# A change to a kernel

A Trainium2 kernel in Tile. Each change is traced through the code before it is run; then its result is given, and at the end why.

## The inputs

From the reference program:

~~~python
D_MODEL = 1024
BATCH = 1
SEQ = 512
DEPTH = 1
MOBA_HEADS = 8
HEAD_DIM = 64
MOBA_WIDTH = MOBA_HEADS * HEAD_DIM
MOBA_BLOCK = 256
MOBA_TOPK = 3
MOBA_Q_CHUNK = 32
ROPE_THETA = 500000.0
ROPE_DIM = HEAD_DIM // 4
RWKV_HEADS = 8
RWKV_WIDTH = RWKV_HEADS * HEAD_DIM
RWKV_DECAY_LORA = 64
RWKV_AAA_LORA = 64
RWKV_GATE_LORA = 128
RWKV_SHIFT_WIDTH = 3 * RWKV_WIDTH + RWKV_DECAY_LORA + RWKV_AAA_LORA + RWKV_GATE_LORA
GN_EPS = 64e-5
IN_SIZES = (MOBA_WIDTH, MOBA_WIDTH, MOBA_WIDTH, RWKV_SHIFT_WIDTH, 2 * D_MODEL)
IN_WIDTH = sum(IN_SIZES)
PEER_HEADS = 8
PEER_NKEYS = 128
PEER_EXPERTS = PEER_NKEYS * PEER_NKEYS
PEER_QDIM = 256
PEER_HALF = PEER_QDIM // 2
PEER_TOPK = 16
PEER_CHUNK = 128
RMS_EPS = 1e-6
NEG_INF = -1e30
kernel_name = 'hybrid_moba_rwkv7_peer_adaln'
~~~

The reference program's inputs, by name, type and shape:

~~~text
x: float32 [1, 512, 1024]
c: float32 [1, 1024]
positions: int32 [1, 512]
w_ada: float32 [1, 1024, 6144]
b_ada: float32 [1, 6144]
norm1_g: float32 [1, 1024]
w_in: float32 [1, 1024, 5376]
q_norm_g: float32 [1, 64]
k_norm_g: float32 [1, 64]
rwkv_mu: float32 [1, 1792]
rwkv_w0: float32 [1, 512]
rwkv_w2: float32 [1, 64, 512]
rwkv_a0: float32 [1, 512]
rwkv_a2: float32 [1, 64, 512]
rwkv_g2: float32 [1, 128, 512]
rwkv_k_k: float32 [1, 512]
rwkv_k_a: float32 [1, 512]
rwkv_r_k: float32 [1, 8, 64]
rwkv_ln_g: float32 [1, 512]
rwkv_ln_b: float32 [1, 512]
w_proj_moba: float32 [1, 512, 1024]
w_proj_rwkv: float32 [1, 512, 1024]
w_out: float32 [1, 1024, 1024]
norm2_g: float32 [1, 1024]
peer_wq: float32 [1, 1024, 2048]
peer_subkeys: float32 [1, 8, 2, 128, 128]
peer_u: float32 [1, 16384, 1024]
peer_v: float32 [1, 16384, 1024]
~~~

## The kernel

This version passes the check below. Parts that the changes do not touch are left out, as marked.

~~~python
import math
from contextlib import ExitStack
import numpy as np
import concourse.bass as bass
import concourse.tile as tile
from concourse import mybir
from concourse._compat import with_exitstack
F32 = mybir.dt.float32
F32R = mybir.dt.float32r
I32 = mybir.dt.int32
U32 = mybir.dt.uint32
I8 = mybir.dt.int8
AF = mybir.ActivationFunctionType
ALU = mybir.AluOpType
AX = mybir.AxisListType
PSUM = bass.MemoryType.PSUM
DRAM = bass.MemoryType.DRAM
D, S = 1024, 512
KAPPA = math.exp(-0.5)
NB2 = 16
NXS = 16
NKV = 12
NAT = 5
NPP = 4
NWF = 3
NCAND = 50
LAG = 66
NSP = 50
HP = 3000
NWM = 3
FR = 1.3
N0 = 120
NS = 30
NS0 = 30
PK = (5, 7)
DKD = 2
NI = 27
NO = 16
NT0 = 10
G0 = 0
G1 = 6
GP = "DDA"
E0 = 14
DR = 2.0
EQD = (1,)
KG = 7
GQ = 0.75
B0 = 6
GV = (1, 1, 3)
NST = 32
NQ = 4
NTD = 384
CB = {"c": 0, "b_ada": 8, "norm1_g": 56, "norm2_g": 64, "mu": 72, "w0": 86, "a0": 90,
      "k_k": 94, "k_a": 98, "r_k": 102, "ln_g": 106, "ln_b": 110}
NCOL = 114
@with_exitstack
def kernel_body(ctx: ExitStack, tc: tile.TileContext, A):
    nc = tc.nc
    PE, ACT, DVE, POOL, SP = nc.tensor, nc.scalar, nc.vector, nc.gpsimd, nc.sync
    con0 = ctx.enter_context(tc.tile_pool(name="con0", bufs=1))
    sm = ctx.enter_context(tc.tile_pool(name="sm", bufs=3))
    dr = ctx.enter_context(tc.tile_pool(name="dr", bufs=1, space=DRAM))
    wp = ctx.enter_context(tc.tile_pool(name="wp", bufs=2))
    pmm = ctx.enter_context(tc.tile_pool(name="pmm", bufs=2, space=PSUM))
    at = ctx.enter_context(tc.tile_pool(name="at", bufs=1))
    bx = ctx.enter_context(tc.tile_pool(name="bx", bufs=1))
    kvs = ctx.enter_context(ExitStack())
    kvp = kvs.enter_context(tc.tile_pool(name="kvp", bufs=1))
    pats = ctx.enter_context(ExitStack())
    pat = pats.enter_context(tc.tile_pool(name="pat", bufs=3, space=PSUM))
    ph1 = ctx.enter_context(ExitStack())
    b2 = ph1.enter_context(tc.tile_pool(name="b2", bufs=1))
    pfss = ctx.enter_context(ExitStack())
    pfs = pfss.enter_context(tc.tile_pool(name="pfs", bufs=1, space=PSUM))
    con = ph1.enter_context(tc.tile_pool(name="con", bufs=1, side="right"))
    def mmtile():
        return pmm.tile([128, 512], F32, name="mm")
    def rwtile():
        return prw.tile([128, 512], F32, name="rwp")
    def attile():
        return pat.tile([128, 512], F32, name="atp")
    def half(name, n=512, dt=F32):
        return b2.tile([128, n], dt, name=name, tag="b2", bufs=NB2)
    def xhalf(name, dt=F32R):
        return bx.tile([128, 512], dt, name=name, tag="xs", bufs=NXS)
    def kvhalf(name, dt=F32):
        return kvp.tile([128, 512], dt, name=name, tag="kv", bufs=NKV)
    def ahalf(name, n=512, dt=F32):
        return at.tile([128, n], dt, name=name, tag="at", bufs=NAT)
    def v4(t):
        return t.rearrange("p (a t) -> p a t", a=4)
    def v2(t):
        return t.rearrange("p (a t) -> p a t", a=2)
    def half4(name):
        return v4(half(name))
    def bc3(ap, n):
        return ap.rearrange("p (a o) -> p a o", o=1).broadcast_to([128, ap.shape[1], n])
    def bcm(ap, n):
        return ap.rearrange("p (o a) -> p o a", o=1).broadcast_to([128, n, ap.shape[1]])
    def follow(i, after):
        if after is not None:
            tc.add_manual_dep(i.ins, after.ins.name,
                              mybir.DependencyInfo(mybir.DependencyClass.NoSync, mybir.DependencyReason.DATA), reason="pace")
    last_mod = None
    def cdma(t, src, eng=SP):
        follow(eng.dma_start(t, src), last_mod)
    def cload(pool, name, key, shape, eng=SP):
        t = pool.tile(shape, F32, name=name)
        cdma(t, A[key], eng)
        return t
    scr = con.tile([128, D], F32, name="scr")
    scp = pfs.tile([128, D], F32, name="scp")
    ones = con0.tile([128, 129], F32, name="ones")
    POOL.memset(ones, 1.0)
    crow = wp.tile([128, D], F32, name="crow", tag="wf", bufs=NWF)
    ACT.dma_start(crow[0:1], bass.AP(tensor=A["c"].tensor, offset=A["c"].offset, ap=[[0, 1], [1, D]]))
    sgc = wp.tile([128, D], F32, name="sgc", tag="wf", bufs=NWF)
    for i in range(2):
        cs = slice(i * 512, (i + 1) * 512)
        ps = mmtile()
        PE.matmul(ps, ones[0:1, 0:128], crow[0:1, cs], start=True, stop=True)
        ACT.activation(sgc[:, cs], ps, AF.Tanh, scale=0.5)
        DVE.scalar_tensor_tensor(scp[:, cs], sgc[:, cs], 1.0, ps, op0=ALU.add, op1=ALU.mult)
    cols = cload(con0, "cols", "cols", [128, NCOL], ACT)
    ident = cload(con0, "ident", "k_ident", [128, 128], ACT)
    def col(name, j=0, n=1):
        return cols[:, CB[name] + j:CB[name] + j + n]
    def newton(v, y, t, n=3):
        vi, yi = v.bitcast(I32), y.bitcast(I32)
        DVE.tensor_scalar(yi, vi, 1, None, op0=ALU.logical_shift_right)
        DVE.tensor_scalar(yi, yi, -1, 0x5F3759DF, op0=ALU.mult, op1=ALU.add)
        for _ in range(n):
            DVE.tensor_tensor(t, y, y, op=ALU.mult)
            DVE.scalar_tensor_tensor(t, t, -0.5, v, op0=ALU.mult, op1=ALU.mult)
            i = DVE.scalar_tensor_tensor(y, t, 1.5, y, op0=ALU.add, op1=ALU.mult)
        return i
    modc = con0.tile([128, 6, 8], F32, name="modc")
    s1 = con0.tile([128, 8], F32, name="s1")
    s2 = con0.tile([128, 8], F32, name="s2")
    def mod_col(ci, j, after=None, scr=scr):
        w = con.tile([128, D], F32, name="wmod", bufs=NWM)
        SP.dma_start(w, A["w_ada"][8 * ci + j])
        i = DVE.tensor_tensor_reduce(out=w, in0=w, in1=scr, op0=ALU.mult, op1=ALU.add, scale=0.5, scalar=0.0,
                                 accum_out=modc[:, ci, j:j + 1])
        follow(i, after)
        return i
    def x_tile(hf, j, eng, new):
        t = new("x_", dt=F32)
        eng.dma_start(v2(t), A["x"][hf * 256:(hf + 1) * 256, j * 256:(j + 1) * 256].rearrange("(i p) c -> p i c", i=2))
        return v2(t)
    def to_channels(x, hf, j, raw, ss, share=False):
        for i in range(2):
            sq = at.tile([128, 256], F32, name="sqx", bufs=2)
            if hf == 0:
                ACT.activation(sq, x[:, i], AF.Square, accum_out=ss[:, 2 * hf + i, j:j + 1])
            else:
                DVE.tensor_tensor_reduce(out=sq, in0=x[:, i], in1=x[:, i], op0=ALU.mult, op1=ALU.add, scale=1.0, scalar=0.0,
                                         accum_out=ss[:, 2 * hf + i, j:j + 1])
        ps = attile()
        for k2 in range(2):
            for i in range(2):
                o = (2 * k2 + i) * 128
                PE.transpose(ps[:, o:o + 128], x[:, i, k2 * 128:(k2 + 1) * 128], ident)
        for k2 in range(2):
            (DVE.tensor_copy if hf and share else ACT.copy)(raw(2 * j + k2)[:, hf * 256:(hf + 1) * 256], ps[:, k2 * 256:(k2 + 1) * 256])
    last_rms = [None]
    def rms_rows(ss, rb):
        n = ss.shape[1]
        v, y, t = [sm.tile([128, 4], F32, name=nm)[:, 0:n] for nm in ("vv", "ry", "rt")]
        DVE.tensor_reduce(v, ss, axis=AX.X, op=ALU.add)
        DVE.tensor_scalar(v, v, 1.0 / D, 1e-6, op0=ALU.mult, op1=ALU.add)
        newton(v, y, t)
        dg = ahalf("dg4", n * 128).rearrange("p (a t) -> p a t", a=n)
        last_rms[0] = DVE.tensor_tensor(dg, bcm(ident, n), bc3(y, 128), op=ALU.mult)
        for i in range(n):
            PE.matmul(rb[:, i * 128:(i + 1) * 128], ones[:, 0:128], dg[:, i], start=True, stop=True)
        return rb
    raws = [half("raw") for _ in range(8)]
    raw = raws.__getitem__
    ss = sm.tile([128, 4, 4], F32, name="ss")
    xts = [[x_tile(hf, j, SP, xhalf) for hf in range(2)] for j in range(4)]
    for j in range(4):
        for hf in range(2):
            to_channels(xts[j][hf], hf, j, raw, ss, share=j < 3)
    with tc.high_priority(offset=HP):
        rb_ = rms_rows(ss, attile())
# ... lines 187 to 191 left out
    X = [lambda k, x=x: x[k] for x in Xs]
    FIRST = (12, 13, 4, 5, 6)
    fps, fw = {}, {}
    def first_weights(n):
        ct = FIRST[n]
        w = wp.tile([128, 1024], F32, name="wf", bufs=NWF)
        SP.dma_start(w, A["w_in_c"][ct])
        if n < 2:
            hl = [wp.tile([128, 1024], F32R, name=nm, bufs=2) for nm in ("whi", "wlo")]
# ... lines 201 to 207 left out
        fps[ct] = mmtile() if n < 2 else pfs.tile([128, 512], F32, name="fp") if n == 2 else attile()
        fw[ct] = parts
    b1 = sm.tile([128, 8], F32, name="b1", bufs=1)
# ... lines 211 to 223 left out
        ACT.activation(raw(k), raw(k), AF.Identity, scale=s1[:, k:k + 1], bias=modc[:, 0, k:k + 1])
# ... lines 225 to 233 left out
    prw = ph1.enter_context(tc.tile_pool(name="prw", bufs=3, space=PSUM))
    NEXT = {}
    for ct in (7, 0):
        NEXT[ct] = wp.tile([128, 1024], F32, name="wf", bufs=NWF)
        cdma(NEXT[ct], A["w_in_c"][ct])
    iota = cload(con0, "iota", "k_iota", [128, 128])
    pos = con.tile([128, 4], I32, name="pos")
    cdma(pos, A["positions"])
    ms, mi = [con.tile([128, 512], I8, name=n) for n in ("ms", "mi")]
# ... lines 243 to 253 left out
    wl = con.tile([128, 512], F32, name="wl")
# ... lines 255 to 257 left out
    def rowbc(t, src, n):
        cdma(t, bass.AP(tensor=src.tensor, offset=src.offset, ap=[[0, 128], [1, n]]))
    qkg = con.tile([128, 2, 64], F32, name="qkg")
    rowbc(qkg[:, 0], A["q_norm_g"], 64)
    rowbc(qkg[:, 1], A["k_norm_g"], 64)
    w0h, a0h, kah, omka = [con.tile([128, 4], F32, name=n) for n in ("w0h", "a0h", "kah", "omka")]
# ... lines 264 to 266 left out
    G3 = [con.tile([128, 3, 4, 128], F32, name=f"G3_{i}") for i in range(2)]
    At = [con.tile([128, 512], F32, name=f"At_{i}") for i in range(2)]
    SBD = con.tile([128, 4, 128], F32, name="SBD")
    for t in G3 + At + [SBD]:
        POOL.memset(t, 0.0)
    sincos = con.tile([128, 4, 2, 16], F32, name="sincos")
    def rope_angles(after):
        posf = con.tile([128, 4], F32, name="posf")
        follow(DVE.tensor_copy(posf, pos), after)
        ang = con.tile([128, 4, 8], F32, name="ang")
        for t in range(4):
            DVE.tensor_scalar(ang[:, t], inv8, posf[:, t:t + 1], None, op0=ALU.mult)
        rn = con.tile([128, 4, 8], F32, name="rn")
        MAGIC = 12582912.0
        DVE.tensor_scalar(rn, ang, 1.0 / (2 * math.pi), None, op0=ALU.mult)
        DVE.tensor_scalar(rn, rn, MAGIC, None, op0=ALU.add)
# ... lines 283 to 290 left out
        DVE.tensor_tensor(rn, rn, ang, op=ALU.max)
# ... lines 292 to 295 left out
    gt_d = {ci: dr.tile([128, D], F32, name=f"gt_d{ci}") for ci in (2, 5)}
    def mod_steps():
        for ci in (2, 5, 4, 3):
            for j in range(8):
                mod_col(ci, j, mpace[0])
                yield
            DVE.tensor_tensor(modc[:, ci], modc[:, ci], col("b_ada", 8 * ci, 8), op=ALU.add)
        DVE.scalar_tensor_tensor(s2, modc[:, 4], 1.0, col("norm2_g", 0, 8), op0=ALU.add, op1=ALU.mult)
    mpace = [None]
    msteps = mod_steps()
    def mods(n, after=None):
        mpace[0] = after
        for _ in range(n):
            next(msteps, None)
    def gate_rows(*cis):
        for ci in cis:
            for g in range(2):
                ps = mmtile()
                for k in range(4):
                    dg = at.tile([128, 128], F32, name="dg", bufs=2)
                    DVE.tensor_scalar(dg, ident, modc[:, ci, 4 * g + k:4 * g + k + 1], None, op0=ALU.mult)
                    PE.matmul(ps[:, k * 128:(k + 1) * 128], ones[:, 0:128], dg, start=True, stop=True)
                t = ahalf("gtr")
                ACT.activation(t, ps, AF.Copy, scale=0.5 if ci == 2 else 1.0)
                SP.dma_start(gt_d[ci][:, g * 512:(g + 1) * 512], t)
    chain, filled = [None] * N0, [0.0]
    def cmm(f, *a, **k):
        i = f(*a, **k)
        chain.append(i)
        return i
    def fill(i, n):
        if len(chain) > N0:
            follow(i, chain[min(int(filled[0] * FR), len(chain) - 1)])
            filled[0] += n / 512
        return i
    nsplit = [0]
    nmod, marks = [0], []
    def wload(src):
        w = wp.tile([128, 1024], F32, name="wf", bufs=NWF)
        cdma(w[:, :src.shape[1]], src)
        return w
    def wsplit(src, parts=None, w=None):
        n = src.shape[1]
        w = wload(src) if w is None else w
        hi, lo = parts or [wp.tile([128, 1024], F32R, name=nm, bufs=2) for nm in ("whi", "wlo")]
        ACT.copy(hi[:, :n], w[:, :n])
        nsplit[0] += 1
        eng = DVE if nsplit[0] % 2 else POOL
        eng.tensor_tensor(lo[:, :n], w[:, :n], hi[:, :n].bitcast(F32), op=ALU.subtract)
        return hi, lo
    def w_cm(w, x, k0, nk, n=512):
        hi, lo = w
        ps = mmtile()
        for k in range(nk):
            ks = slice((k0 + k) * 128, (k0 + k + 1) * 128)
            for n, (l, r) in enumerate(((hi, x[0]), (hi, x[1]), (lo, x[0]))):
                i = fill(PE.matmul(ps, l[:, ks], r(k), start=k == 0 and n == 0, stop=k == nk - 1 and n == 2), 512)
        mods(nmod[0], i)
        return ps
    def w_cm_halves(ws, x, nk):
        pss = [mmtile() for _ in range(2)]
        for hf in range(2):
            ts = slice(hf * 256, (hf + 1) * 256)
            for (hi, lo), ps in zip(ws, pss):
                for k in range(nk):
                    ks = slice(k * 128, (k + 1) * 128)
                    for n, (l, r) in enumerate(((hi, x[0]), (hi, x[1]), (lo, x[0]))):
                        PE.matmul(ps[:, ts], l[:, ks], r(k)[:, ts], start=hf == 0 and k == 0 and n == 0, stop=hf == 1 and k == nk - 1 and n == 2)
        return pss
# ... lines 365 to 385 left out
    def hilo(src, hi, lo, eng=None):
        ACT.copy(hi, src)
        (eng or DVE).tensor_tensor(lo, src, hi.bitcast(F32), op=ALU.subtract)
    EN = ("KK", "RR", "Bq", "Kq", "zv", "gl", "bg")
    e_d = {n: dr.tile([128, 4, 512], F32, name=f"e_{n}") for n in EN}
    ee = con.tile([128, 4, 2, 4], F32, name="ee")
    def shifted(ct, out):
        ps = fps.pop(ct) if ct in fps else w_cm(wsplit(A["w_in_c"][ct], w=NEXT.pop(ct, None)), X, 0, 8)
        z = ahalf("z", 516)
        POOL.memset(z[:, 0:1], 0.0)
        ACT.copy(z[:, 1:513], ps)
        dz = ahalf("dz")
        POOL.tensor_tensor(dz, z[:, 0:512], z[:, 1:513], op=ALU.subtract)
        DVE.scalar_tensor_tensor(out, dz, col("mu", ct), z[:, 1:513], op0=ALU.mult, op1=ALU.add)
    def zhalf(name, ct):
        z = half(name)
        shifted(ct, z)
        return z
# ... lines 404 to 414 left out
        ACT.activation(e2, sg, AF.Exp, scale=-0.5 * KAPPA)
        ACT.activation(e3, sg, AF.Exp, scale=0.5 * KAPPA)
# ... lines 417 to 421 left out
        ACT.activation(aa, pa, AF.Tanh, scale=0.5, bias=a0h[:, p:p + 1])
        pg = attile()
        PE.matmul(pg, g2[:, cs], lg, start=True, stop=True)
        ACT.copy(gg, pg)
        ACT.activation(gl, pg, AF.Copy, scale=col("ln_g", p))
# ... lines 427 to 436 left out
        DVE.scalar_tensor_tensor(kk, aa, 1.0, kk, op0=ALU.add, op1=ALU.mult)
        DVE.scalar_tensor_tensor(v4(kk), v4(kk), 0.5, e3[:, :, 1:], op0=ALU.mult, op1=ALU.mult)
        SP.dma_start(e_d["Bq"][:, p], kk)
        ACT.activation(aa, aa, AF.Identity, scale=kah[:, p:p + 1], bias=omka[:, p:p + 1])
        DVE.tensor_tensor(zk, zk, aa, op=ALU.mult)
# ... lines 442 to 448 left out
        ps = attile()
        PE.matmul(ps, bones, tmp, start=True, stop=True)
        zv = zhalf("zv", 8 + p)
        SP.dma_start(e_d["zv"][:, p], zv)
        DVE.tensor_tensor(tmp, ps, zv, op=ALU.mult)
# ... lines 454 to 456 left out
    def half4_(name):
        return half(name, 516).rearrange("p (a t) -> p a t", a=4)
# ... lines 459 to 462 left out
        ACT.activation(lg, lg, AF.Tanh, scale=0.5)
        POOL.tensor_scalar(lg, lg, 0.5, 0.5, op0=ALU.mult, op1=ALU.add)
        zk = []
        ps = rwtile()
# ... lines 467 to 479 left out
    def qk_parts(pss, qi, g):
        ss, y, t = [sm.tile([128, 2, 8], F32, name=n) for n in ("qss", "qy", "qt")]
# ... lines 482 to 491 left out
        for hf, qf in enumerate(qfs):
            qn = qf.rearrange("p (h j) -> p h j", h=8)
            POOL.tensor_tensor(qn, qn, qkg[:, qi:qi + 1].broadcast_to([128, 8, 64]), op=ALU.mult)
            r1, r2 = [at.tile([128, 2, 4, 16], F32, name=nm, bufs=1) for nm in ("r1", "r2")]
            x = qf.rearrange("p (i h j) -> p i h j", i=2, h=4)
            def table(n, a):
                return sincos[:, 2 * hf:2 * hf + 2, n:n + 1, a:a + 8 if n else 16].broadcast_to([128, 2, 4, 8 if n else 16])
# ... lines 499 to 503 left out
        def channels_first(after):
            for hf, qf in enumerate(qfs):
                pT = attile()
                for c in range(2):
                    for i in range(2):
                        o = (2 * c + i) * 128
                        m = PE.transpose(pT[:, o:o + 128], qf[:, i * 256 + c * 128:i * 256 + (c + 1) * 128], ident)
                        follow(m, after[hf])
                dst = kvhalf("qkT")
                ACT.copy(dst, pT)
                for c in range(2):
                    (qT, kT)[qi][hf, 2 * g + c] = v2(dst)[:, c]
# ... lines 516 to 533 left out
    o_d = [dr.tile([128, 4, 512], F32, name=f"o_d{n}") for n in range(2)]
    def bc4(ap):
        return ap.rearrange("p (o a) -> p o a", o=1).broadcast_to([128, 4, ap.shape[1]])
    def chunk_load(c, names):
        r = []
        for n in names:
            r.append(half4(n))
            SP.dma_start(r[-1], e_d[n][:, :, c * 128:(c + 1) * 128])
        return r
    XTs_, kq_, toks_, in_ = {}, {}, {}, {}
    def inverses(c):
        KK, Bq = in_[c] = chunk_load(c, ("KK", "Bq"))
        R = con.tile([128, 8, 16, 16], F32, name="R", bufs=1)
        for s in range(2):
# ... lines 548 to 553 left out
            C = con.tile([128, 64], F32, name="C", bufs=2).rearrange("p (h t) -> p h t", h=4)
# ... lines 555 to 571 left out
        Y = con.tile([128, 128], F32, name="Yd", bufs=1).rearrange("p (h t) -> p h t", h=8)
        follow(DVE.tensor_copy(Y, bcm(dl16, 8)), lastD)
        tm = con.tile([128, 128], F32, name="tm", bufs=1).rearrange("p (h t) -> p h t", h=8)
# ... lines 575 to 580 left out
        for s in range(2):
            XT, XX = half4("XT"), half4("XX")
# ... lines 583 to 592 left out
        for l in range(2):
            for s in range(2):
                XT, XX = XTs[s], XXs[s]
# ... lines 596 to 612 left out
        for s in range(2):
            XT, XX = XTs[s], XXs[s]
# ... lines 615 to 626 left out
    def tokens(c):
        KK, Bq = in_[c]
        RR, Kq, zv = chunk_load(c, ("RR", "Kq", "zv"))
        kq = con.tile([128, 4, 2, 2, 64], F32, name="kq")
# ... lines 631 to 652 left out
    def state(c):
# ... lines 654 to 672 left out
        for g in range(2):
            Wp, Up = [[kq[:, p, n].rearrange("p s j -> p (s j)") for p in (2 * g, 2 * g + 1)] for n in range(2)]
            if not first:
# ... lines 676 to 682 left out
                MZ = half4("MZ")
# ... lines 684 to 713 left out
    def group_norm(c):
# ... lines 715 to 718 left out
        ps = rwtile()
        cmm(PE.matmul, ps, bones, yf, start=True, stop=True)
# ... lines 721 to 724 left out
        ps = rwtile()
        for p in range(4):
            cmm(PE.matmul, ps[0:8, 0:128], sel8[:, p], sq[:, p * 128:(p + 1) * 128], start=p == 0, stop=p == 3)
        v, y, t = [sm.tile([8, 128], F32, name=n, bufs=1) for n in ("hv", "hy", "ht")]
        DVE.tensor_scalar(v, ps[0:8, 0:128], 1.0 / 64, 64e-5, op0=ALU.mult, op1=ALU.add)
        yield
        newton(v, y, t)
        rs = rwtile()
        for p in range(4):
            cmm(PE.matmul, rs[:, p * 128:(p + 1) * 128], sel8t[:, p], y, start=True, stop=True)
        DVE.tensor_tensor(yf, yf, rs, op=ALU.mult)
        yield
        eng = POOL if c < 3 else DVE
        eng.tensor_tensor(ysb, ysb, gl, op=ALU.mult)
        eng.tensor_tensor(ysb, ysb, bg, op=ALU.add)
        if c < 3:
            SP.dma_start(o_d[1][:, :, ts], ysb)
    def scores(p, tt, s):
        nk, hf, rows = (tt + 1) * 128, tt // 2, slice(64 * s, 64 * s + 64)
        ps = attile()
        for h_ in range(hf + 1):
            n = min(256, nk - 256 * h_)
            PE.matmul(ps[:, 256 * h_:256 * h_ + n], qT[hf, p][rows, (tt % 2) * 128:(tt % 2 + 1) * 128], kT[h_, p][rows, 0:n], start=True, stop=True)
        mx = sm.tile([128, 1], F32, name="mx")
        DVE.tensor_tensor_reduce(out=ps[:, 0:nk], in0=ps[:, 0:nk], in1=cneg[:, 512 - nk:512], op0=ALU.add, op1=ALU.min,
                                 scale=-0.125, scalar=3.0e38, accum_out=mx)
        P = at.tile([128, 512], F32, name="P", tag="pp", bufs=NPP)
        se = sm.tile([128, 1], F32, name="se")
        ACT.activation(P[:, 0:nk], ps[:, 0:nk], AF.Exp, scale=-1.0, bias=mx, accum_out=se)
        rc = sm.tile([128, 1], F32, name="rc")
        DVE.reciprocal(rc, se)
# ... lines 756 to 758 left out
    def outputs(p, tt, s, P):
        nk, rows, hd = (tt + 1) * 128, slice(64 * s, 64 * s + 64), 2 * p + s
        pT = attile()
        for kt in range(tt + 1):
            PE.transpose(pT[:, kt * 128:(kt + 1) * 128], P[:, kt * 128:(kt + 1) * 128], ident)
        PT = at.tile([128, 512], F32, name="PT", tag="pp", bufs=NPP)
        ACT.copy(PT[:, 0:nk], pT[:, 0:nk])
        if s == 0:
            pos_[0] = attile()
        po = pos_[0]
        for kt in range(tt + 1):
            PE.matmul(po[rows, 0:128], vtok[kt][:, hd * 64:(hd + 1) * 64], PT[:, kt * 128:(kt + 1) * 128], start=kt == 0, stop=kt == tt)
        if s == 1:
            o_ = at.tile([128, 128], F32, name="o_", bufs=2)
            ACT.copy(o_, po[:, 0:128])
            SP.dma_start(o_d[0][:, p, tt * 128:(tt + 1) * 128], o_)
    gates_d = [dr.tile([128, 512], F32, name=f"gates_d{j}") for j in range(16)]
    def gates(js):
        for j in js:
            ps = w_cm(wsplit(A["w_in_c"][14 + j]), X, 0, 8)
            g_ = ahalf("g_")
            ACT.activation(g_, ps, AF.Tanh, scale=0.5)
            SP.dma_start(gates_d[j], g_)
    hd_ = [dr.tile([128, 4, 2, 256], F32, name=f"h_d{i}") for i in range(2)]
    vals, inds, ioe = {}, {}, []
    def top16(src, v, ix):
        s_ = qg.tile([128, 128], F32, name="s_", bufs=2)[:, :src.shape[1]]
        DVE.max(out=v[:, 0:8], in_=src)
        DVE.max_index(out=ix[:, 0:8], in_max=v[:, 0:8], in_values=src)
        DVE.match_replace(out=s_, in_to_replace=v[:, 0:8], in_values=src, imm_value=-3.0e38)
        DVE.max(out=v[:, 8:16], in_=s_)
        DVE.max_index(out=ix[:, 8:16], in_max=v[:, 8:16], in_values=s_)
    m_d = [dr.tile([128, 512], F32, name=f"m_d{j}") for j in range(8)]
    def parts_of(n):
        o = [[xhalf("oh_") for _ in range(4)] for _ in range(2)]
        m = 512 - 128 * n
        for p in range(4):
            of = ahalf("of")[:, 0:m]
            SP.dma_start(of, o_d[n][:, p, 0:m])
            hilo(of, o[0][p][:, 0:m], o[1][p][:, 0:m])
        if n:
            with tc.high_priority(offset=HP):
                for p in range(4):
                    hilo(in_[3][:, p], o[0][p][:, m:], o[1][p][:, m:])
        return [lambda k, x=x: x[k] for x in o]
    def proj(n, o, done):
        for j in range(8):
            if j % 2 == 0:
                w = wsplit(A[("w_proj_moba", "w_proj_rwkv")[n]][j // 2])
            g_ = ahalf("g_")
            SP.dma_start(g_, gates_d[8 * n + j])
            DVE.scalar_tensor_tensor(g_, g_, 1.0, w_cm(w, o, 4 * (j % 2), 4), op0=ALU.add, op1=ALU.mult)
            done(j, g_)
    def mixer(o):
        mx = [qg.tile([128, 8, 512], F32R, name=f"mx{i}", tag="stg", bufs=2) for i in range(2)]
        def merge(j, m):
            m1 = ahalf("m1")
            SP.dma_start(m1, m_d[j])
            POOL.tensor_tensor(m, m, m1, op=ALU.add)
            hilo(m, mx[0][:, j], mx[1][:, j])
        proj(1, o, merge)
        return [lambda k, x=x: x[:, k] for x in mx]
    def out_norm(m):
        ss = sm.tile([128, 4, 4], F32, name="ss2", bufs=1)
        raws = [xhalf("raw", F32) for _ in range(8)]
        raw = raws.__getitem__
        for j in range(4):
            gt1 = at.tile([128, 256], F32, name="gt1", bufs=1)
            SP.dma_start(gt1, gt_d[2][:, j * 256:(j + 1) * 256])
            xs = [x_tile(hf, j, SP, ahalf) for hf in range(2)]
            if j == 3:
                first_q = [wsplit(A["peer_wq"][n], [x2p.tile([128, D], F32R, name=nm, tag=nm, bufs=b) for nm, b in tb])
                           for n, tb in enumerate(((("row", 4), ("row", 4)), (("row", 4), ("gacc", 1))))]
            pss = w_tm(A["w_out"][j], m, halves=j == 3)
            for hf in range(2):
                hm = v2(ahalf("hm"))
                DVE.tensor_tensor(hm, v2(pss[hf]), bcm(gt1, 2), op=ALU.mult)
                (POOL if j < 3 else DVE).tensor_tensor(xs[hf], xs[hf], hm, op=ALU.add)
                SP.dma_start(hd_[hf][:, j], xs[hf])
                to_channels(xs[hf], hf, j, raw, ss)
        for hf in range(2):
            ts = slice(hf * 256, (hf + 1) * 256)
            rb = rms_rows(ss[:, 2 * hf:2 * hf + 2], attile()[:, 0:256])
            for k in range(8):
                r, hi_, lo_ = raw(k)[:, ts], x2[0][:, k, ts], x2[1][:, k, ts]
                DVE.scalar_tensor_tensor(r, r, s2[:, k:k + 1], rb, op0=ALU.mult, op1=ALU.mult)
                if k % 2:
                    ACT.activation(r, r, AF.Identity, bias=modc[:, 3, k:k + 1])
                    ACT.copy(hi_, r)
                    POOL.tensor_tensor(lo_, r, hi_.bitcast(F32), op=ALU.subtract)
                else:
                    ACT.activation(hi_, r, AF.Identity, bias=modc[:, 3, k:k + 1])
                    DVE.scalar_tensor_tensor(lo_, r, modc[:, 3, k:k + 1], hi_.bitcast(F32), op0=ALU.add, op1=ALU.subtract)
        pts = [attile() for _ in range(2)]
        for k in range(8):
            x1 = raw(k)[:, 0:128]
            if k % 2 == 0:
                ACT.activation(x1, x1, AF.Identity, bias=modc[:, 3, k:k + 1])
            PE.transpose(pts[k // 4][:, (k % 4) * 128:(k % 4 + 1) * 128], x1, ident)
        for i in range(2):
            ACT.copy(xtok[:, i * 512:(i + 1) * 512], pts[i])
        return first_q
    def queries(first_q):
        vi_ = [qg.tile([128, 512], F32, name="vi", bufs=4) for _ in range(4)]
        for i, t in enumerate(vi_):
            vals[i] = t[:, 0:256].rearrange("p (j q n) -> p j q n", j=8, q=2)
            inds[i] = t[:, 256:512].rearrange("p (j q n) -> p j q n", j=8, q=2).bitcast(U32)
        x = [lambda k, x=x: x[:, k] for x in x2]
        for j in range(8):
            ky = qg.tile([128, 2, 128], F32, name="keys", bufs=1)
            SP.dma_start(ky, A["subkeys"][j])
            pq, ws = [], [A["peer_wq"][2 * j + q_] for q_ in range(2)]
            pss = w_cm_halves(first_q, x, 8) if j == 0 else (w_cm(wsplit(w), x, 0, 8) for w in ws)
            for ps in pss:
                pq_ = ahalf("pq_")
                ACT.copy(pq_, ps)
                pq.append(pq_)
            for h_ in range(2):
                pS = attile()
                for i in range(2):
                    for q_ in range(2):
                        o, t0 = (2 * i + q_) * 128, (2 * h_ + i) * 128
                        PE.matmul(pS[:, o:o + 128], pq[q_][:, t0:t0 + 128], ky[:, q_], start=True, stop=True)
                sc_ = ahalf("sc_")
                ACT.copy(sc_, pS)
                for i in range(2):
                    for q_ in range(2):
                        o = (2 * i + q_) * 128
                        top16(sc_[:, o:o + 128], vals[2 * h_ + i][:, j, q_], inds[2 * h_ + i][:, j, q_])
    def best_of(tt, hh):
        hs = slice(4 * hh, 4 * hh + 4)
        wa, wb = [at.tile([128, 512], F32, name=nm, tag="pp", bufs=NPP) for nm in ("wa", "wb")]
        indf = wa[:, 0:128].rearrange("p (j q n) -> p j q n", j=4, q=2)
        bi_ = wa[:, 128:192].rearrange("p (j n) -> p j n", j=4).bitcast(U32)
        bf_ = wa[:, 192:256].rearrange("p (j n) -> p j n", j=4)
        cs_, ci_ = [wb[:, n * 4 * NCAND:(n + 1) * 4 * NCAND].rearrange("p (j n) -> p j n", j=4) for n in range(2)]
        vs, bv_ = vals[tt][:, hs], gat[tt][:, hs]
        DVE.tensor_copy(indf, inds[tt][:, hs])
        DVE.tensor_scalar(indf[:, :, 0], indf[:, :, 0], 128.0, None, op0=ALU.mult)
# ... lines 898 to 907 left out
        for j in range(8):
            h_, k_ = j // 2, (j % 2) * 8
            eq = qg.tile([128, 8 * NCAND], F32, name="eq", bufs=3).rearrange("p (k n) -> p k n", k=8)
            DVE.tensor_tensor(eq, bc3(bf_[:, h_, k_:k_ + 8], NCAND), bcm(ioe[0][:, 0:NCAND], 8), op=ALU.is_equal)
            (DVE if tt in EQD else POOL).tensor_tensor(eq, eq, ci_[:, h_:h_ + 1].broadcast_to([128, 8, NCAND]), op=ALU.mult)
            o = (8 * hh + j) * 8
            DVE.tensor_reduce(idf[tt][:, o:o + 8], eq, axis=AX.X, op=ALU.add)
    def best(tt):
        for hh in range(2):
            best_of(tt, hh)
        g_ = gat[tt]
        gs = sm.tile([128, 8], F32, name="gs")
        DVE.tensor_copy(gs, g_[:, :, 0])
        DVE.tensor_tensor(g_, g_, bc3(gs, 16), op=ALU.subtract)
        ACT.activation(g_, g_, AF.Exp)
        gs = sm.tile([128, 8], F32, name="gs")
        DVE.tensor_reduce(gs, g_, axis=AX.X, op=ALU.add)
        DVE.reciprocal(gs, gs)
        DVE.tensor_tensor(g_, g_, bc3(gs, 16), op=ALU.mult)
    def attend(hf):
        todo = [(p, tt, s) for p in range(4) for tt in range(2 * hf, 2 * hf + 2) for s in range(2)]
        P = None
        for n, h in enumerate(todo):
            nP = scores(*h)
            if n:
                outputs(*todo[n - 1], P)
            P = nP
        outputs(*todo[-1], P)
    def together(*gs):
        steps = [[g, 0, n] for g, n in gs]
        while steps:
            st = min(steps, key=lambda t: t[1] / t[2])
            st[1] += 1
            if next(st[0], st) is st:
                steps.remove(st)
    def rwkv(c):
        def others():
            yield from state(c)
            yield from group_norm(c)
            if c < 3:
                yield from tokens(c + 1)
        with tc.high_priority(offset=HP):
            if c < 3:
                together((inverses(c + 1), NI), (others(), NO))
            else:
                together((others(), 1))
    rwkv_in()
# ... lines 955 to 966 left out
    gates(range(12, 16))
    proj(0, parts_of(0), lambda j, m: SP.dma_start(m_d[j], m))
    o_rwkv = parts_of(1)
    chain.clear()
# ... lines 971 to 973 left out
    x2p = ctx.enter_context(tc.tile_pool(name="x2p", bufs=1, side="right", reuse_waits="tile"))
    x2 = [x2p.tile([128, 8, 512], F32R, name=f"x2_{w}") for w in range(2)]
    idf = [x2p.tile([128, 128], F32, name=f"idf{i}") for i in range(4)]
    gat = [x2p.tile([128, 8, 16], F32, name=f"gat{i}") for i in range(4)]
    gidx = x2p.tile([128, 128], I32, name="gidx")
    gh = x2p.tile([128, 128], F32, name="gh")
    gacc = [None]
    xtok = x2p.tile([128, D], F32, name="xtok")
    pace = [None]
    more = []
    def gather_row(key, s_):
        nrow[0] += 1
        if more and nrow[0] % 6 > 3:
            row = more[0].tile([128, D], F32, name="rowq", bufs=2)
        else:
            row = x2p.tile([128, D], F32, name="row", bufs=4)
        i = POOL.indirect_dma_start(out=row, out_offset=None, in_=A[key],
                                    in_offset=bass.IndirectOffsetOnAxis(ap=gidx[:, s_:s_ + 1], axis=0))
        follow(i, pace[0])
        return row
    nrow, ahead = [-1], []
    fetches = iter([(key, s_) for key in ("peer_u", "peer_v") for s_ in range(128)])
    def next_row():
        while len(ahead) < (5 if more else 3):
            n = next(fetches, None)
            if n is None:
                break
            ahead.append(gather_row(*n))
        return ahead.pop(0)
    def gather_steps():
        DVE.tensor_copy(gidx, idf[0])
        gacc[0] = x2p.tile([128, D], F32, name="gacc")
        POOL.memset(gacc[0], 0.0)
        for s_ in range(128):
            row = next_row()
            DVE.tensor_tensor_reduce(out=row, in0=row, in1=xtok, op0=ALU.mult, op1=ALU.add, scale=1.0, scalar=0.0,
                                     accum_out=gh[:, s_:s_ + 1])
            yield
        ACT.activation(gh, gh, AF.Gelu)
        DVE.tensor_tensor(gh, gh, gat[0].rearrange("p h k -> p (h k)"), op=ALU.mult)
        for s_ in range(128):
            row = next_row()
            DVE.scalar_tensor_tensor(gacc[0], row, gh[:, s_:s_ + 1], gacc[0], op0=ALU.mult, op1=ALU.add)
            yield
    gsteps = gather_steps()
    def gather(n, after=None):
        pace[0] = after
        for _ in range(n):
            next(gsteps, None)
    sb1 = ctx.enter_context(ExitStack())
    qg = sb1.enter_context(tc.tile_pool(name="qg", bufs=1, reuse_waits="tile"))
    pg_ = sb1.enter_context(tc.tile_pool(name="pg_", bufs=3, space=PSUM, reuse_waits="tile"))
    ges = {}
    ge_d = [dr.tile([128, NTD], F32, name=f"ge_d{e}") for e in range(NSP)]
    def dense_h(e):
        f = wp.tile([128, D], F32, name="wf", bufs=NWF)
        SP.dma_start(f, A["peer_ut"][e])
        uh = wp.tile([128, D], F32R, name="whi", bufs=2)
        ul = wp.tile([128, D], F32R, name="wlo", bufs=2)
        ACT.copy(uh, f)
        (POOL if e < LAG else DVE).tensor_tensor(ul, f, uh.bitcast(F32), op=ALU.subtract)
        ps = mmtile()
        n = 0
        for k in range(8):
            ks = slice(k * 128, (k + 1) * 128)
            for l, r in ((uh, x2[0]), (uh, x2[1]), (ul, x2[0])):
                i = PE.matmul(ps[:, 0:NTD], l[:, ks], r[:, k, 128:512], start=n == 0, stop=n == 23)
                if E0 <= e < LAG:
                    follow(i, quads[min(95, int((e - E0 + n / 24) * DR))])
                n += 1
        ge = bx.tile([128, NTD], F32, name="ge", tag="xs", bufs=NXS)
        ACT.activation(ge, ps[:, 0:NTD], AF.Gelu)
        if e < NSP:
            SP.dma_start(ge_d[e], ge)
        else:
            ges[e] = ge
        return i
    G_d = dr.tile([128 // NQ, 128, NTD // NST, NQ, NST], F32, name="G_d")
    sTs, gdue, quads = {}, [0], []
    def gates_prep(tt):
        sT = ahalf("sT").rearrange("p (n t) -> p n t", n=4)
        ii = ahalf("ii", 384)
        i1i, i1f, i2f = ii[:, 0:128].bitcast(I32), ii[:, 128:256], ii[:, 256:384]
        DVE.tensor_copy(i1i, idf[tt])
        DVE.tensor_scalar(i1i, i1i, 7, None, op0=ALU.logical_shift_right)
        DVE.tensor_copy(i1f, i1i)
        DVE.scalar_tensor_tensor(i2f, i1f, -128.0, idf[tt], op0=ALU.mult, op1=ALU.add)
        ps = pg_.tile([128, 512], F32, name="pg")
        for n, src in enumerate((i1f, i2f, gat[tt].rearrange("p h k -> p (h k)"))):
            PE.transpose(ps[:, n * 128:(n + 1) * 128], src, ident)
        ACT.copy(sT[:, 0:3], ps[:, 0:384].rearrange("p (n t) -> p n t", n=3))
        ACT.activation(sT[:, 3], ps[:, 256:384], AF.Copy, scale=-1.0)
        sTs[tt] = sT
    iop = []
    def gates_dense(k):
        iot = iop[0][:, 0:128]
        stg = qg.tile([128, 128, NST], F32, name="stg", tag="stg", bufs=2)
        for t4 in range(NST // 4):
            t0 = k * NST + t4 * 4
            sT, tk = sTs[1 + t0 // 128], slice(t0 % 128, t0 % 128 + 4)
            oh2 = qg.tile([128, 4, 128], F32, name="oh2", bufs=2)
            ohg = qg.tile([128, 4, 128], F32, name="ohg", bufs=2)
            DVE.tensor_tensor(oh2, bc3(sT[:, 1, tk], 128), bcm(iot, 4), op=ALU.is_equal)
            tq = t0 % 128
            if GP[t4 % len(GP)] == "D":
                for t in range(4):
                    DVE.tensor_scalar(ohg[:, t], iot, sT[:, 0, tq + t:tq + t + 1], sT[:, 2, tq + t:tq + t + 1], op0=ALU.is_equal, op1=ALU.mult)
            elif GP[t4 % len(GP)] == "A":
                for t in range(4):
                    g = sT[:, 2, tq + t:tq + t + 1]
                    ACT.activation(ohg[:, t], iot, AF.Abs, scale=-1.0, bias=sT[:, 0, tq + t:tq + t + 1])
                    ACT.activation(ohg[:, t], ohg[:, t], AF.Relu, scale=sT[:, 3, tq + t:tq + t + 1], bias=g)
            else:
                DVE.tensor_tensor(ohg, bc3(sT[:, 0, tk], 128), bcm(iot, 4), op=ALU.is_equal)
                for t in range(4):
                    ACT.activation(ohg[:, t], ohg[:, t], AF.Copy, scale=sT[:, 2, tq + t:tq + t + 1])
            pg = pg_.tile([128, 512], F32, name="pg")
            for t in range(4):
                i = PE.matmul(pg[:, t * 128:(t + 1) * 128], oh2[:, t], ohg[:, t], start=True, stop=True)
            quads.append(i)
            if k >= KG:
                gdue[0] += GQ
                gather(int(gdue[0]), i)
                gdue[0] -= int(gdue[0])
            ACT.copy(stg[:, :, t4 * 4:t4 * 4 + 4].rearrange("p i t -> p t i"), pg.rearrange("p (t i) -> p t i", t=4))
        SP.dma_start(G_d[:, :, k].rearrange("a b q t -> b a (q t)"), stg.rearrange("p (a q) t -> p a (q t)", q=NQ))
    first_q = out_norm(mixer(o_rwkv))
    ioe.append(attile())
    ACT.copy(ioe[0][:, 0:128], iota)
    queries(first_q)
    iop.append(attile())
    ACT.copy(iop[0][:, 0:128], iota)
    best(1)
    gates_prep(1)
    for k in range(12):
        if k == B0:
            best(0)
        if k in (4, 8):
            best(1 + k // 4)
            gates_prep(1 + k // 4)
        gates_dense(k)
    if B0 == 12:
        best(0)
    for e in range(LAG):
        dense_h(e)
    sb1.close()
    pats.close()
    q3 = ctx.enter_context(tc.tile_pool(name="q3", bufs=1, reuse_waits="tile"))
    more.append(q3)
    pac = ctx.enter_context(tc.tile_pool(name="pac", bufs=1, space=PSUM, reuse_waits="tile"))
    acc = [pac.tile([128, 512], F32, name=f"acc{i}") for i in range(6)]
    gt_ = [None]
    def dense_v(e):
        if e % NQ == 0:
            gt_[0] = q3.tile([128, NTD // NST, NQ, NST], F32, name="gt_", bufs=2)
            SP.dma_start(gt_[0], G_d[e // NQ])
        if e < NSP:
            ge = ahalf("ger", NTD)
            SP.dma_start(ge, ge_d[e])
        else:
            ge = ges.pop(e)
        g3 = ge.rearrange("p (k t) -> p k t", t=NST)
        DVE.tensor_tensor(g3, g3, gt_[0][:, :, e % NQ], op=ALU.mult)
        ah = q3.tile([128, NTD], F32R, name="ah", bufs=2)
        al = q3.tile([128, NTD], F32R, name="al", bufs=2)
        ACT.copy(ah, ge)
        DVE.tensor_tensor(al, ge, ah.bitcast(F32), op=ALU.subtract)
        f = q3.tile([128, D], F32, name="vf", bufs=3)
        SP.dma_start(f, A["peer_v"][e * 128:(e + 1) * 128])
        vh = q3.tile([128, D], F32R, name="vh", bufs=2)
        vl = q3.tile([128, D], F32R, name="vl", bufs=2)
        ACT.copy(vh, f)
        DVE.tensor_tensor(vl, f, vh.bitcast(F32), op=ALU.subtract)
        return ah, al, vh, vl
    def products(es, parts):
        i = None
        for t in range(3):
            ts, last = slice(t * 128, (t + 1) * 128), i
            for e, (ah, al, vh, vl) in zip(es, parts):
                for l, r in ((ah, vh), (ah, vl), (al, vh)):
                    for d in range(2):
                        i = PE.matmul(acc[2 * t + d], l[:, ts], r[:, d * 512:(d + 1) * 512],
                                      start=e == 0 and l is ah and r is vh, stop=e == 127 and l is al)
                        if len(es) > 1:
                            follow(i, last)
        return i
    due = 0
    for e in range(128):
        parts = dense_v(e)
        if e == 126:
            last2 = parts
            continue
        i = products((126, 127), (last2, parts)) if e == 127 else products((e,), (parts,))
        if e + LAG < 128:
            dense_h(e + LAG)
        due += GV[0] if e + LAG < 128 else GV[1] if e < NSP else GV[2]
        gather(int(due), i)
        due -= int(due)
    gather(256, i)
    gt2 = [None] * 2
    for tt, d in [(tt, d) for tt in range(4) for d in range(2)]:
        ds_ = slice(d * 512, (d + 1) * 512)
        if tt == 0:
            gt2[d] = xhalf("gt2", F32)
            SP.dma_start(gt2[d], gt_d[5][:, ds_])
        hh = xhalf("hh", F32)
        SP.dma_start(v2(hh), hd_[tt // 2][:, 2 * d:2 * d + 2, tt % 2])
        o = ahalf("o")
        src = gacc[0][:, ds_] if tt == 0 else acc[2 * (tt - 1) + d]
        DVE.tensor_tensor(o, src, gt2[d], op=ALU.mult)
        (POOL if d else DVE).tensor_tensor(o, o, hh, op=ALU.add)
        SP.dma_start(A["out"][tt * 128:(tt + 1) * 128, ds_], o)
def _cm(w):
    k, n = w.shape
    return w.reshape(k // 128, 128, n // 128, 128).transpose(2, 1, 0, 3).reshape(n // 128, 128, k)
def _tm(w):
    k, n = w.shape
    return w.reshape(2, 4, 128, n // 256, 256).transpose(3, 0, 2, 1, 4).reshape(n // 256, 2, 128, 1024)
def _pc(v):
    return v.reshape(-1, 128).T
def arrays(inputs):
    I = {k: np.asarray(v) for k, v in inputs.items()}
# ... lines 1196 to 1198 left out
    r["cols"] = np.concatenate([_pc(v) for v in (
        I["c"][0], I["b_ada"][0], I["norm1_g"][0], I["norm2_g"][0], I["rwkv_mu"][0], I["rwkv_w0"][0], I["rwkv_a0"][0],
        I["rwkv_k_k"][0], I["rwkv_k_a"][0], I["rwkv_r_k"][0].reshape(-1), I["rwkv_ln_g"][0], I["rwkv_ln_b"][0])], axis=1)
    for n in ("q_norm_g", "k_norm_g", "rwkv_w2", "rwkv_a2", "rwkv_g2"):
        r[n] = I[n][0]
# ... lines 1204 to 1211 left out
    r["subkeys"] = I["peer_subkeys"][0].transpose(0, 3, 1, 2)
    r["peer_v"] = I["peer_v"][0]
    r["peer_u"] = I["peer_u"][0]
    r["peer_ut"] = I["peer_u"][0].reshape(128, 128, 8, 128).transpose(0, 3, 2, 1).reshape(128, 128, 1024)
    i = np.arange(128)
    strict = (i[:, None] < i[None, :]).astype(np.float32)
    incl = (i[:, None] <= i[None, :]).astype(np.float32)
    r["k_m4"] = np.stack([np.tile(strict, (1, 4)), np.tile(incl, (1, 4))])
    lv = [((i[None, :] >> l) + 1 == (i[:, None] >> l)) & ((i[None, :] >> l) % 2 == 0) for l in (4, 5)]
    lv.append(i[:, None] // 16 == i[None, :] // 16)
    r["k_lvl"] = np.stack(lv, axis=1).astype(np.float32)
    r["k_dl16"] = (i[:, None] % 16 == np.arange(16)[None, :]).astype(np.float32)
    r["k_iota"] = np.tile(np.arange(128, dtype=np.float32), (128, 1))
# ... lines 1225 to 1231 left out
    r["k_sel8t"] = s8.transpose(2, 1, 0)
    r["k_cneg"] = np.concatenate([np.zeros((128, 384)), np.where(i[None, :] <= i[:, None], 0, -1e30)], axis=1).astype(np.float32)
    inv = (np.float32(500000.0) ** (-(np.arange(8, dtype=np.float32) * np.float32(2)) / np.float32(16))).astype(np.float32)
    r["k_inv8"] = np.tile(inv, (128, 1))
    return {k: np.ascontiguousarray(v) for k, v in r.items()}
def kernel(**inputs):
    import concourse.bacc as bacc
    from concourse.bass_utils import run_bass_kernel_spmd
    host = arrays(inputs)
    nc = bacc.Bacc("TRN2", target_bir_lowering=False, num_devices=1)
    A = {n: nc.dram_tensor(f"in_{n}", a.shape, mybir.dt.from_np(a.dtype), kind="ExternalInput").ap() for n, a in host.items()}
    A["out"] = nc.dram_tensor("out_0_dram", (S, D), F32, kind="ExternalOutput").ap()
    with tile.TileContext(nc, schedule_with_timeline_sim=True) as tc:
        kernel_body(tc, A)
    r = run_bass_kernel_spmd(nc, [{f"in_{n}": a for n, a in host.items()}], core_ids=[0])
    return np.asarray(r.results[0]["out_0_dram"]).reshape(1, S, D)
~~~

## The check

Each version is built for the chip and then run in the instruction-level simulator with its race detector on. The run must end, and the outputs must be finite and agree with the reference within bounds. A version can fail by a data race, a semaphore race, a deadlock, NaN or inf, wrong values, a read of memory that it has not written, or a refusal by the build. The simulator fills memory that was never written with NaN and refuses most reads of bytes that still belong to an earlier tile. Tile gives a tile its slot at its first write; tiles of one tag take their slots in the order in which the code first writes them, while other ready work may be reordered; a deadlock over slots is found when the kernel is built.

## Change 1, to the kernel above

~~~diff
--- before.py
+++ after.py
@@ -43,13 +43,15 @@
 E0 = 14
 DR = 2.0
 EQD = (1,)
-KG = 7
+KG = 5
 GQ = 0.75
 B0 = 6
-GV = (1, 1, 3)
+GV = (1.4, 1.4, 3)
 NST = 32
 NQ = 4
 NTD = 384
+NX = 32
+NTU = NTD - NX
 CB = {"c": 0, "b_ada": 8, "norm1_g": 56, "norm2_g": 64, "mu": 72, "w0": 86, "a0": 90,
       "k_k": 94, "k_a": 98, "r_k": 102, "ln_g": 106, "ln_b": 110}
 NCOL = 114
@@ -851,12 +853,19 @@
                     DVE.scalar_tensor_tensor(lo_, r, modc[:, 3, k:k + 1], hi_.bitcast(F32), op0=ALU.add, op1=ALU.subtract)
         pts = [attile() for _ in range(2)]
         for k in range(8):
-            x1 = raw(k)[:, 0:128]
+            x1 = raw(k)[:, 0:128 + NX]
             if k % 2 == 0:
                 ACT.activation(x1, x1, AF.Identity, bias=modc[:, 3, k:k + 1])
-            PE.transpose(pts[k // 4][:, (k % 4) * 128:(k % 4 + 1) * 128], x1, ident)
+            PE.transpose(pts[k // 4][:, (k % 4) * 128:(k % 4 + 1) * 128], x1[:, 0:128], ident)
         for i in range(2):
             ACT.copy(xtok[:, i * 512:(i + 1) * 512], pts[i])
+        for i in range(2):
+            pt = attile()
+            for k in range(4):
+                PE.transpose(pt[0:NX, k * 128:(k + 1) * 128], raw(4 * i + k)[:, 128:128 + NX], ident)
+            xc = ahalf("xc")
+            ACT.copy(xc[0:NX], pt[0:NX])
+            SP.dma_start(xx_d[:, i * 512:(i + 1) * 512], xc[0:NX])
         return first_q
     def queries(first_q):
         vi_ = [qg.tile([128, 512], F32, name="vi", bufs=4) for _ in range(4)]
@@ -981,6 +990,12 @@
     xtok = x2p.tile([128, D], F32, name="xtok")
     pace = [None]
     more = []
+    xx_d = dr.tile([NX, D], F32, name="xx_d")
+    xq = [x2p.tile([128, NX], F32, name=f"xq{i}") for i in range(3)]
+    xidx = x2p.tile([128, NX], I32, name="xidx")
+    def quarters(f):
+        for g in range(4):
+            f(slice(g * NX, (g + 1) * NX))
     def gather_row(key, s_):
         nrow[0] += 1
         if more and nrow[0] % 6 > 3:
@@ -988,11 +1003,11 @@
         else:
             row = x2p.tile([128, D], F32, name="row", bufs=4)
         i = POOL.indirect_dma_start(out=row, out_offset=None, in_=A[key],
-                                    in_offset=bass.IndirectOffsetOnAxis(ap=gidx[:, s_:s_ + 1], axis=0))
+                                    in_offset=bass.IndirectOffsetOnAxis(ap=(gidx if s_ < 128 else xidx)[:, s_ % 128:s_ % 128 + 1], axis=0))
         follow(i, pace[0])
         return row
     nrow, ahead = [-1], []
-    fetches = iter([(key, s_) for key in ("peer_u", "peer_v") for s_ in range(128)])
+    fetches = iter([("peer_u", 128 + s_) for s_ in range(NX)] + [(key, s_) for key in ("peer_u", "peer_v") for s_ in range(128)])
     def next_row():
         while len(ahead) < (5 if more else 3):
             n = next(fetches, None)
@@ -1001,8 +1016,28 @@
             ahead.append(gather_row(*n))
         return ahead.pop(0)
     def gather_steps():
+        ix, gx, hx = xq
+        xt = x2p.tile([128, D], F32, name="xt", tag="gacc", bufs=1)
+        gf = gat[1].rearrange("p h k -> p (h k)")
+        quarters(lambda q: SP.dma_start(ix[q], idf[1][0:NX, q]))
+        quarters(lambda q: SP.dma_start(gx[q], gf[0:NX, q]))
+        quarters(lambda q: SP.dma_start(xt[q], xx_d))
+        DVE.tensor_copy(xidx, ix)
         DVE.tensor_copy(gidx, idf[0])
-        gacc[0] = x2p.tile([128, D], F32, name="gacc")
+        for s_ in range(NX):
+            row = next_row()
+            DVE.tensor_tensor_reduce(out=row, in0=row, in1=xt, op0=ALU.mult, op1=ALU.add, scale=1.0, scalar=0.0,
+                                     accum_out=hx[:, s_:s_ + 1])
+            yield
+        ACT.activation(hx, hx, AF.Gelu)
+        DVE.tensor_tensor(hx, hx, gx, op=ALU.mult)
+        quarters(lambda q: SP.dma_start(gf[0:NX, q], hx[q]))
+        ps = pg_.tile([128, 512], F32, name="pg")
+        PE.transpose(ps[:, 0:128], gf, ident)
+        ACT.copy(sTs[1][:, 2, 0:NX], ps[:, 0:NX])
+        ACT.activation(sTs[1][:, 3, 0:NX], ps[:, 0:NX], AF.Copy, scale=-1.0)
+        exact.append(True)
+        gacc[0] = x2p.tile([128, D], F32, name="gacc", tag="gacc", bufs=1)
         POOL.memset(gacc[0], 0.0)
         for s_ in range(128):
             row = next_row()
@@ -1015,6 +1050,7 @@
             row = next_row()
             DVE.scalar_tensor_tensor(gacc[0], row, gh[:, s_:s_ + 1], gacc[0], op0=ALU.mult, op1=ALU.add)
             yield
+    exact = []
     gsteps = gather_steps()
     def gather(n, after=None):
         pace[0] = after
@@ -1024,7 +1060,7 @@
     qg = sb1.enter_context(tc.tile_pool(name="qg", bufs=1, reuse_waits="tile"))
     pg_ = sb1.enter_context(tc.tile_pool(name="pg_", bufs=3, space=PSUM, reuse_waits="tile"))
     ges = {}
-    ge_d = [dr.tile([128, NTD], F32, name=f"ge_d{e}") for e in range(NSP)]
+    ge_d = [dr.tile([128, NTU], F32, name=f"ge_d{e}") for e in range(NSP)]
     def dense_h(e):
         f = wp.tile([128, D], F32, name="wf", bufs=NWF)
         SP.dma_start(f, A["peer_ut"][e])
@@ -1037,12 +1073,12 @@
         for k in range(8):
             ks = slice(k * 128, (k + 1) * 128)
             for l, r in ((uh, x2[0]), (uh, x2[1]), (ul, x2[0])):
-                i = PE.matmul(ps[:, 0:NTD], l[:, ks], r[:, k, 128:512], start=n == 0, stop=n == 23)
+                i = PE.matmul(ps[:, 0:NTU], l[:, ks], r[:, k, 128 + NX:512], start=n == 0, stop=n == 23)
                 if E0 <= e < LAG:
                     follow(i, quads[min(95, int((e - E0 + n / 24) * DR))])
                 n += 1
-        ge = bx.tile([128, NTD], F32, name="ge", tag="xs", bufs=NXS)
-        ACT.activation(ge, ps[:, 0:NTD], AF.Gelu)
+        ge = bx.tile([128, NTU], F32, name="ge", tag="xs", bufs=NXS)
+        ACT.activation(ge, ps[:, 0:NTU], AF.Gelu)
         if e < NSP:
             SP.dma_start(ge_d[e], ge)
         else:
@@ -1065,7 +1101,7 @@
         ACT.activation(sT[:, 3], ps[:, 256:384], AF.Copy, scale=-1.0)
         sTs[tt] = sT
     iop = []
-    def gates_dense(k):
+    def gates_dense(k, n):
         iot = iop[0][:, 0:128]
         stg = qg.tile([128, 128, NST], F32, name="stg", tag="stg", bufs=2)
         for t4 in range(NST // 4):
@@ -1091,7 +1127,7 @@
             for t in range(4):
                 i = PE.matmul(pg[:, t * 128:(t + 1) * 128], oh2[:, t], ohg[:, t], start=True, stop=True)
             quads.append(i)
-            if k >= KG:
+            if n >= KG:
                 gdue[0] += GQ
                 gather(int(gdue[0]), i)
                 gdue[0] -= int(gdue[0])
@@ -1108,10 +1144,13 @@
     for k in range(12):
         if k == B0:
             best(0)
-        if k in (4, 8):
-            best(1 + k // 4)
-            gates_prep(1 + k // 4)
-        gates_dense(k)
+        if k in (3, 7):
+            best(2 + k // 4)
+            gates_prep(2 + k // 4)
+        if k == 11:
+            while not exact:
+                gather(1, quads[-1])
+        gates_dense((k + 1) % 12, k)
     if B0 == 12:
         best(0)
     for e in range(LAG):
@@ -1128,16 +1167,17 @@
             gt_[0] = q3.tile([128, NTD // NST, NQ, NST], F32, name="gt_", bufs=2)
             SP.dma_start(gt_[0], G_d[e // NQ])
         if e < NSP:
-            ge = ahalf("ger", NTD)
+            ge = ahalf("ger", NTU)
             SP.dma_start(ge, ge_d[e])
         else:
             ge = ges.pop(e)
-        g3 = ge.rearrange("p (k t) -> p k t", t=NST)
-        DVE.tensor_tensor(g3, g3, gt_[0][:, :, e % NQ], op=ALU.mult)
+        g3 = gt_[0][:, :, e % NQ]
+        DVE.tensor_tensor(g3[:, 1:], ge.rearrange("p (k t) -> p k t", t=NST), g3[:, 1:], op=ALU.mult)
         ah = q3.tile([128, NTD], F32R, name="ah", bufs=2)
         al = q3.tile([128, NTD], F32R, name="al", bufs=2)
-        ACT.copy(ah, ge)
-        DVE.tensor_tensor(al, ge, ah.bitcast(F32), op=ALU.subtract)
+        ah3, al3 = [t.rearrange("p (k t) -> p k t", t=NST) for t in (ah, al)]
+        ACT.copy(ah3, g3)
+        DVE.tensor_tensor(al3, g3, ah3.bitcast(F32), op=ALU.subtract)
         f = q3.tile([128, D], F32, name="vf", bufs=3)
         SP.dma_start(f, A["peer_v"][e * 128:(e + 1) * 128])
         vh = q3.tile([128, D], F32R, name="vh", bufs=2)
~~~

### Trace

1. The hunks, in order.
   - Constants: `KG` 7 to 5, `GV` to 1.4, new `NX = 32`, `NTU = 352`. `B0 = 6` is untouched.
   - `out_norm`: the bias slice widens to 160 columns; two `attile` banks, two `xc` tiles (tag "at") and stores to `xx_d` are added.
   - `x2p`: `xq` (three tiles) and `xidx` are added, 128 B each per partition, plus DRAM `xx_d` [32, 1024].
   - Gathers: the index comes from `xidx` for `s_ >= 128`, and 32 fetches go in front.
   - `gather_steps`: `xt` in tag "gacc", twelve quarter DMAs, 32 dot steps, a Gelu, a write-back into `gat[1]`, a transpose into a `pg` bank, and a patch of `sTs[1]`.
   - `dense_h` and `ge_d` shrink to 352 columns.
   - `gates_dense(k, n)`: block order is 1..11, 0; preparations move to k = 3 and 7; there is a drain at k = 11.
   - `dense_v`: the product is written into `gt_`, with block 0 unmultiplied.

2. `out_norm`. Is the bias added exactly once for columns 128:160? For odd `k`, `ACT.activation(r, r, AF.Identity, bias=...)` already covers `ts` = 0:256 of the first half. For even `k`, `r` has no bias until `x1`, now 160 wide. The `lo_` read of unbiased `r` precedes it in program order, so Tile orders the in-place write behind it. It is once in both cases.

3. New transposes. The input is [128, 32] F32, the identity [128, 128], the output `pt[0:32, k*128:...]`, so K = 128 and M = 32. Four outputs of 512 B fill one 2 KiB bank. `ACT.copy` moves it to `xc[0:32]`, and DMA reads SBUF, not PSUM. Both halves of `xx_d` are written before `gather_steps` is first advanced. This closes.

4. Exact-row layout. `quarters` puts slot columns g*32..g*32+31 of tokens 0..31 on partitions g*32..g*32+31. `xt[q]` gets the 32 rows of `xx_d`, so partition g*32+t holds token 128+t in each quarter. Column `s_` of `xidx` then indexes slot g*32+s_ of token t. The write-back `gf[0:NX, q] <- hx[q]` inverts the same map. The values agree.

5. Patch. `PE.transpose(ps[:, 0:128], gf, ident)` gives [slot, token]; columns 0:32 go to `sTs[1][:, 2]` and negated to `[:, 3]`. `gates_dense(0, 11)` reads t0 = 0..31, exactly those columns. Blocks 1..3 read columns 32..127, untouched.

6. Block order. At loop k = 3 the block is 4, t0 = 128, needing `sTs[2]`; `best(2 + 3 // 4)` = `best(2)` runs just before. At k = 7 the block is 8, needing `sTs[3]`; `best(3)` runs just before. Each block is built once and `quads` still reaches 96 entries for `quads[min(95, ...)]`.

7. Does the patch come before block 0? Steps begin in iteration n = 5. Eight quads add 0.75 each, so 6 advances per iteration: n = 5..10 give 36. The 33rd advance leaves the 32-row loop and executes `exact.append(True)`, which is in n = 10. The `while not exact` loop at k = 11 then has nothing to do. The order is right.

8. First advance in detail. In `gates_dense(6, 5)`, t4 = 0 brings `gdue` to 0.75, no advance; t4 = 1 brings it to 1.5 and calls `gather(1, i)`. The generator starts: `xt` is taken, the quarter DMAs read `idf[1]` and `gat[1]`, and both were written by `best(1)` before the loop. Then `DVE.tensor_copy(xidx, ix)`, whose four quarters cover all 128 partitions.

9. The next line is `DVE.tensor_copy(gidx, idf[0])`. Who has written `idf[0]` by then? The printed writer is `DVE.tensor_reduce(idf[tt][:, o:o + 8], ...)` in `best_of`, reached for tt = 0 only through `best(0)`. That call sits under `if k == B0`, B0 = 6, at the top of loop iteration k = 6. The copy is issued inside iteration k = 5. So in program order the read precedes every write of `idf[0]`. `x2p.tile(...)` itself writes nothing, and no memset covers it.

10. Could the tracker turn it round? Dependencies follow the order of the code: the later `best(0)` becomes a write after this read, not its source. Before the change, n started at 7, after `best(0)` at 6; lowering `KG` to 5 removes that margin. Nothing re-copies `gidx` afterwards, so even a tolerated read would leave bad indices for all 256 `s_ < 128` gathers. The left-out part of `best_of` cannot help, as the function has not run for tt = 0.

11. Slots of tag "at". `sTs[1]` now lives to block 0 at k = 11, while two more preparations take two tiles each: sT1, ii1, sT2, ii2, sT3, ii3, six over NAT = 5. Slots come from a free pool, and `ii1` is finished before the third pair. Three live plus one scratch fit five. This closes under that allocation.

12. Tag "gacc". `first_q`'s low part, `xt` and `gacc[0]` take its one slot in that order; the last `xt` read is the 32nd dot, before `gacc`'s memset. Nothing later reads `xt`.

13. Dense side. The moving operand `r[:, k, 160:512]` is 352 wide, within the 512 fp32 columns that the Trainium skill's PSUM page gives one bank. `ge` as (k t) is [11, 32], matching `g3[:, 1:]`; block 0 of `g3` already holds gate times Gelu. `ah3` and `al3` cover all 384 columns. Gather steps total 288, and `gather(256, i)` drains the rest. New SBUF is 512 B; parts are left out, so no total is formed.

14. Weighing. The layout, patch and dense arithmetic hold. The certain fault is `idf[0]` copied in iteration 5 while its first write is issued in iteration 6, on any schedule. The simulator would find unwritten bytes at that copy; the build might object to a tile read with no earlier write, which is less likely to be the label. The forecast is a read of never-written memory.

Verdict before the run: it reads memory that it has not written, or goes out of bounds (chance of passing: 4 in 100).

### Result

The version read memory that it had not written, or went out of bounds.

~~~text
RuntimeError: Attempt to read data for sbuf tensor idf0_5291 (id: 837) accessed memory that's potentially conflicting with
  - G3_0_586 (line 269, id: 129)
~~~

## Trying a fix

Step 9 found this fault: `idf0_5291` (id 837) is read before its first write, over bytes of `G3_0_586` (line 269, id 129). `B0 = 5` restores the order. A second edit spares block 0 the `Abs`/`Relu` form, which needs nonnegative gates; gate times Gelu can be negative.

~~~diff
--- before.py
+++ after.py
@@ -46,5 +46,5 @@
 KG = 5
 GQ = 0.75
-B0 = 6
+B0 = 5
 GV = (1.4, 1.4, 3)
 NST = 32
@@ -1112,5 +1112,5 @@
             DVE.tensor_tensor(oh2, bc3(sT[:, 1, tk], 128), bcm(iot, 4), op=ALU.is_equal)
             tq = t0 % 128
-            if GP[t4 % len(GP)] == "D":
+            if k == 0 or GP[t4 % len(GP)] == "D":
                 for t in range(4):
                     DVE.tensor_scalar(ohg[:, t], iot, sT[:, 0, tq + t:tq + t + 1], sT[:, 2, tq + t:tq + t + 1], op0=ALU.is_equal, op1=ALU.mult)
~~~

At n = 5 `best(0)` now runs before `gates_dense(6, 5)` first advances the gathers, so `gidx` gets written indices. Without the second edit quads 2 and 5 of block 0 would zero negative weights and place wrong positive values at distant indices; `is_equal` and `mult` keep any sign. No tile is added. The moved selection may shift the schedule, and untested value or race faults in the exact rows remain the main risk. Chance of passing: 84 in 100.

The patched version passed the check.

The pass confirms that with both edits the program ends with values in bounds. `B0 = 5` cures the order; `best(0)` moves one iteration earlier. The `k == 0` hunk was never run alone, so its need rests on the arithmetic; it takes two quads of block 0 from ACT to DVE. The `if B0 == 12` branch remains unsafe with `KG = 5`. The patched version was not run on a chip.

## Why change 1 failed

The deciding rule, a refused read of bytes that still belong to an earlier tile, is stated with the check and shown by the message; the order comes from the code.

A chip would be harmed: `gidx` would take leftover contents and is never copied again, so the 256 token-0-block gathers would use wrong rows (not run).

The trace in hindsight. Steps 8 to 10 decided it. Recounted: 6 advances per iteration, 36 by iteration 10, 96 quads, 288 steps, 512 B of new SBUF; all agree.

Step 14 is false in "The simulator would find unwritten bytes at that copy": the message reports bytes that may still belong to `G3_0`, which `POOL.memset(t, 0.0)` had written; what was missing is a write under `idf[0]`.

Step 14 also goes too far in "The layout, patch and dense arithmetic hold". Step 5 matched the columns but not the sign: the `Abs`/`Relu` branch yields `relu(g - g*d)` at index distance d, right only for g of at least 0, and gate times Gelu can be negative. For the same reason step 13 is false of change 1 where it says that block 0 of `g3` "already holds gate times Gelu": quads 2 and 5 of that block do not hold it where the product is negative. The first run stopped before it could show this, and the patched version avoids that branch in block 0, so no result shown tells whether the check's bounds would catch it.

Step 11 rested on how slots are handed out. The patched version keeps those lines, so the result settles that doubt for the check, along with the exact-row layout, block order and dense width of steps 2 to 4, 6, 7 and 13. Step 5, and what step 13 says of block 0, are borne out only with the branch changed.

To carry over. When a start threshold such as `KG` is lowered, list every tile that each advance of the generator reads, the first advance above all, and compare the write that it needs with the iteration in which that advance now falls. When a patch changes what a column such as `sT[:, 2]` holds, test each branch that reads it for the sign it assumes.
